# A change to a kernel

A Trainium2 kernel in raw Bass. Each change is traced through the code before it is run; then its result is given, and at the end why.

## The inputs

From the reference program:

~~~python
D_MODEL = 1024
BATCH = 1
SEQ = 512
DEPTH = 2
NORM_EPS = 1e-6
D_FF = 2816
D_MIX = D_MODEL
MLA_HEADS = 8
MLA_NOPE_DIM = 64
MLA_ROPE_DIM = 32
MLA_V_DIM = 64
MLA_QK_DIM = MLA_NOPE_DIM + MLA_ROPE_DIM
MLA_Q_RANK = 256
MLA_KV_RANK = 128
MLA_WIDTH = MLA_HEADS * MLA_V_DIM
ROPE_THETA = 10000.0
Q_BLOCK = 128
CONV_WIDTH = D_MIX // 4
CONV_KERNEL = 31
HY_WIDTH = D_MIX - MLA_WIDTH - CONV_WIDTH
HY_ORDER = 2
HY_SHORT_KERNEL = 3
HY_EMB_DIM = 33
HY_FILTER_DIM = 64
HY_FAST_DECAY_PCT = 0.3
HY_SLOW_DECAY_PCT = 1.5
HY_DECAY_TARGET = 1e-2
HY_FILTER_OUT = HY_ORDER * 2 * HY_WIDTH
IN_MLA_Q = MLA_Q_RANK
IN_MLA_KV = MLA_KV_RANK
IN_MLA_KPE = MLA_ROPE_DIM
IN_CONV = 2 * CONV_WIDTH
IN_HY = (HY_ORDER + 1) * HY_WIDTH
OFF_Q = 0
OFF_KV = OFF_Q + IN_MLA_Q
OFF_KPE = OFF_KV + IN_MLA_KV
OFF_CONV = OFF_KPE + IN_MLA_KPE
OFF_HY = OFF_CONV + IN_CONV
IN_COLS = OFF_HY + IN_HY
DEPTH_2 = 1
MEM_LEN = 256
HEAD_DIM = 64
NSA_HEADS = 16
NSA_KV_GROUPS = 4
CMP_LEN = 32
CMP_STRIDE = 16
def setup_inputs(seed=0):
    out = dict(first_inputs(seed))
    for name, value in second_inputs(seed + 1).items():
        if name != "x":
            out[name + "_2"] = value
    return out
def setup_inputs(seed=0):
    import zlib
    import numpy as np
    out = dict(_drawn_inputs(seed))
    spreads = {}
    factors = {'conv_ln_b': 2.895,
     'hy_filt_freq': 5.54,
     'g_mix_2': 3.128,
     'cmp_pos_k_2': 64.0,
     'cmp_pos_v_2': 64.0,
     'b_rg_a_2': 33.855,
     'b_rg_i_2': 8.0,
     'g_mem_2': 8.0,
     'g_mlp_2': 10.204,
     'g_final_2': 8.065,
     'conv_b_2': 3.632}
    for name, (base, spread) in spreads.items():
        noise = np.random.default_rng([zlib.crc32(name.encode()), seed]).standard_normal(out[name].shape)
        drawn = base * np.exp(spread * noise) if base else spread * noise
        out[name] = __import__('jax').numpy.asarray(drawn.astype(out[name].dtype))
    for name, factor in factors.items():
        out[name] = (out[name] * factor).astype(out[name].dtype)
    return out
~~~

## The kernel

This version passes the check below. Parts that the changes do not touch are left out, as marked.

~~~python
import math
from contextlib import ExitStack
import numpy as np
import concourse.bass as bass
from concourse import mybir
F32 = mybir.dt.float32
F32R = mybir.dt.float32r
I32 = mybir.dt.int32
ALU = mybir.AluOpType
ACT = mybir.ActivationFunctionType
AX = mybir.AxisListType
P = 128
T = 512
TB = T // P
D = 1024
# ... lines 16 to 20 left out
HEADS, NOPE, ROPE, VDIM = 8, 64, 32, 64
QK = NOPE + ROPE
# ... lines 23 to 25 left out
HYC = 256
HYF = 64
EMB = 33
MEM = 256
HEADS2, GROUPS = 16, 4
HD = 64
NCMP = (T - 32) // 16 + 1
XHEADS = 4
# ... lines 34 to 57 left out
def stream():
    first = {8: 0, 10: 0, 12: 0}
# ... lines 60 to 64 left out
        for part in parts:
# ... lines 66 to 97 left out
def build(nc, d):
# ... lines 99 to 101 left out
    with ctx:
# ... lines 103 to 105 left out
        K1 = 1024
        KB2 = T * 4
        X_AT, U_AT, RING_AT = 0, 16 * K1, 48 * K1
        H_AT = 96 * K1
        TMP_AT = 144 * K1
# ... lines 111 to 123 left out
        full = [place(f"full{i}", [P, T], F32, TMP_AT + (4 + i) * KB2) for i in range(3)]
        sg = [place(f"sg{i}", [P, T], F32, TMP_AT + (7 + i) * KB2) for i in range(2)]
# ... lines 126 to 130 left out
        ident = place("ident", [P, P], F32, at)
        ones = place("ones", [P, P], F32, at + 512)
        rot = place("rot", [P, P], F32, at + 1024)
        mx, nb, sums, e0, ri = (place(name, [P, 8, 4], F32, at + 1536 + 128 * k)
                                for k, name in enumerate(("mx", "nb", "sums", "e0", "ri")))
        assert at + 1536 + 5 * 128 <= 175 * K1
        R_AT = 175 * K1
        def mid(name, shape, at, dt=F32):
            return place(name, shape, dt, at)
# ... lines 140 to 162 left out
        fdif = mid("fdif", [P, TB, 2, HYC], U_AT + 24 * K1)
        idft = mid("idft", [P, 2, TB, T], U_AT)
        v_tok = mid("v_tok", [P, TB, HYC], U_AT + 16 * K1)
        y_spec = mid("y_spec", [P, TB, 2, HYC], U_AT + 20 * K1)
        prod = [mid(f"prod{i}", [P, 2, HYC], U_AT + (28 + 2 * i) * K1) for i in range(2)]
        qn = mid("qn", [P, 2, T], H_AT)
        kvn = mid("kvn", [P, 1, T], H_AT + 4 * K1)
        q_all = mid("q_all", [P, HEADS, T], H_AT + 6 * K1)
        k_all = mid("k_all", [P, HEADS, T], H_AT + 22 * K1)
        v_all = mid("v_all", [P, TB, T], H_AT + 38 * K1)
        kpe_r = mid("kpe_r", [P, T], H_AT + 46 * K1)
# ... lines 174 to 180 stand in the diff
        xpad = [mid(f"xpad{i}", [P, T + 3], H_AT + 8 * K1 + i * 2080) for i in range(2)]
        xc = [mid(f"xc{i}", [P, T], H_AT + (13 + 2 * i) * K1) for i in range(2)]
        rs = mid("rs", [P, T], H_AT + 17 * K1)
        isg = mid("isg", [P, T], H_AT + 19 * K1)
        th = mid("th", [P, T], H_AT + 21 * K1)
# ... lines 186 to 193 left out
        mem_t = mid("mem_t", [P, KC, MEM], H_AT)
        mem_hi = mid("mem_hi", [P, KC, MEM], H_AT + 8 * K1, F32R)
        mem_lo = mid("mem_lo", [P, KC, MEM], H_AT + 16 * K1, F32R)
        kx = mid("kx", [P, 2, MEM], H_AT + 24 * K1)
        vx = mid("vx", [P, 2, MEM], H_AT + 26 * K1)
        qx = mid("qx", [P, 2, T], H_AT + 28 * K1)
        ox = mid("ox", [P, 2, T], H_AT + 32 * K1)
# ... lines 201 to 207 stand in the diff
        c_raw = mid("c_raw", [P, 4, T], H_AT + 40 * K1)
        w_c1 = mid("w_c1", [P, 16, 256], U_AT)
        c_dup = mid("c_dup", [P, GROUPS, T], U_AT + 16 * K1)
# ... lines 211 to 219 stand in the diff
        cmask = mid("cmask", [P, TB, NCMP], TMP_AT + 3 * KB2 + 800)
        causal = mid("causal", [P, P], TMP_AT + 3 * KB2 + 1312)
        cos_c = mid("cos_c", [HD, 2, GROUPS * NCMP], TMP_AT + 8 * KB2 + 768)
        out_t = mid("out_t", [P, KC, T], H_AT)
        psum = ctx.enter_context(nc.psum_tensor("psum", [P, 8 * T], F32))
        banks = [psum[:, T * i:T * i + T] for i in range(8)]
        ring = banks[0:4]
        score = [psum[:, T * i:T * i + 2 * T].rearrange("p (b n) -> p b n", b=2) for i in (4, 2)]
        product = banks[0:2]
        turned = banks[6:8]
        def sem(name):
            return ctx.enter_context(nc.semaphore(name))
        w_loaded = [sem(f"w_loaded{i}") for i in range(RING)]
        w_hi_ready = sem("w_hi_ready")
        w_split = sem("w_split")
        gemm_done = sem("gemm_done")
        aux_done = sem("aux_done")
        taken = [sem(f"taken{i}") for i in range(4)]
        sq_ready = sem("sq_ready")
        sq_used = sem("sq_used")
        rinv_ready = sem("rinv_ready")
        u_full = sem("u_full")
        u_hi_ready = sem("u_hi_ready")
        u_ready = sem("u_ready")
        h_hi_ready = sem("h_hi_ready")
        h_ready = sem("h_ready")
        dve_link = sem("dve_link")
        vec_ready = sem("vec_ready")
        act_ready = sem("act_ready")
        rope_done = sem("rope_done")
# ... lines 250 to 257 stand in the diff
        small_in = sem("small_in")
        tables_in = sem("tables_in")
        out_ready = sem("out_ready")
        pool_tick = sem("pool_tick")
        act_tick = sem("act_tick")
        out_written = sem("out_written")
        block = ctx.enter_context(nc.Block())
        def col(name, layer, k, rows=P):
            c = places[(name, layer) if layer is not None else name] + k
            return cols[0:rows, c:c + 1]
        def wait_taken(eng, m, i=None):
            eng.wait_ge(taken[m % 4], at_turn(m // 4 + 1, 1, i))
        def weights(n, k):
# ... lines 271 to 331 stand in the diff
            sp.dma_start(cols[:, :], d["cols"]).then_inc(consts_in, 16)
            sp.dma_start(ident[:, :], d["ident"]).then_inc(consts_in, 16)
            n = 0
            for k, first, count in plan:
                src = d[f"w{k}"]
                def load(j, i=None):
                    slot = (n + j) % RING
                    if i is not None or n + j >= RING:
                        sp.wait_ge(w_split, at_turn(n + j - RING + 1, RING, i))
                    index = first + j if i is None else i * RING + (first + j)
# ... lines 342 to 358 left out
        def _(pool):
            n = 0
            for k, first, count in plan:
                def split(j, i=None):
# ... lines 363 to 367 left out
                    if i is not None:
                        pool.sem_inc(pool_tick, 1)
                    if i is not None or m >= SPLIT:
                        pool.wait_ge(gemm_done, at_turn(m - SPLIT + 1, RING, i))
                        if i is not None:
                            pool.sem_inc(pool_tick, 1)
# ... lines 374 to 387 left out
        def _(pe):
# ... lines 389 to 393 left out
            def multiply(n, out, k, rhs_hi, rhs_lo, i=None, ready=None):
                pe.wait_ge(w_split, at_turn(n + 1, RING, i))
                hi, lo = weights(n, k)
                for c in range(k):
# ... lines 398 to 401 left out
                    mm = pe.matmul(out, lo[:, c, :], rhs_hi(c), start=False, stop=(c == k - 1))
                mm.then_inc(gemm_done, 1)
# ... lines 404 to 429 left out
            def ffn(parts, per):
                for p, part in enumerate(parts):
                    def up(j, i):
                        ready = u_arrives if i is None and j == 0 and p == 0 else None
                        multiply(w.n + j, open_bank(w.m + j, i)[:, :], KC, lambda c: u_hi[:, c, :],
                                 lambda c: u_lo[:, c, :], i, ready)
                    looped(per * part, up)
                    def down(j, i):
                        ready = (lambda c: pe.wait_ge(h_ready, w.hid + c + 1)) if i is None and j == 0 else None
                        multiply(w.n + j, open_bank(w.m + j, i)[:, :], part, lambda c: h_hi[:, c, :],
                                 lambda c: h_lo[:, c, :], i, ready)
# ... lines 441 to 471 stand in the diff
                                    src = keep[:, b, P * c:P * c + P]
                                else:
# ... lines 474 to 505 stand in the diff
                out = open_bank(m)
                if m_raw is not None:
                    wait_taken(pe, m_raw)
                pe.matmul(out[0:rows, 0:cols_], rot[0:rows, 0:rows], raw, start=True,
                          stop=True).then_inc(aux_done, 1)
                w.rope += 1
            def mixer(layer):
# ... lines 513 to 518 left out
                for t in range(2):
                    pe.wait_ge(vec_ready, v0 + 1 + t)
                    mm = pe.matmul(out[:, :], ones[:, :], conv_acc[:, t, :], start=(t == 0), stop=(t == 1))
                mm.then_inc(aux_done, 1)
# ... lines 523 to 550 left out
                for o in range(2):
                    m = w.bank()
                    out = open_bank(m)
                    for t in range(TB):
                        pe.wait_ge(sq_ready, w.sq + 1)
                        for b in range(2):
                            mm = pe.matmul(out[:, 0:HYC], ones[:, :],
                                           f_abs[t % 2][:, HYC * b:HYC * b + HYC],
                                           start=(t == 0 and b == 0), stop=(t == TB - 1 and b == 1))
                        mm.then_inc(sq_used, 1)
# ... lines 561 to 564 left out
                for j in range(TB):
                    for part, src in ((0, fsum), (1, fdif)):
                        a, m = w.small()
                        out = open_bank(m)
                        for t in range(TB):
                            mm = pe.matmul(out[:, :], dft[:, part, t, P * j:P * j + P],
                                           src[:, t, :, :].rearrange("p o c -> p (o c)"),
                                           start=(t == 0), stop=(t == TB - 1))
                        mm.then_inc(aux_done, 1)
                w.vec += 10
                w.tables += 1
                for o in range(2):
# ... lines 577 to 580 left out
                    for t in range(TB):
                        a, m = w.small()
                        out = open_bank(m)
                        for c in range(2):
                            mm = pe.transpose(out[:, P * c:P * c + P], hy[:, 2 * o + c, P * t:P * t + P],
                                              ident[:, :])
                        mm.then_inc(aux_done, 1)
# ... lines 588 to 590 left out
                    for j in range(TB):
                        a, m = w.small()
                        out = open_bank(m)
                        for part in range(2):
                            for t in range(TB):
                                mm = pe.matmul(out[:, HYC * part:HYC * part + HYC],
                                               dft[:, part, t, P * j:P * j + P], v_tok[:, t, :],
                                               start=(t == 0), stop=(t == TB - 1), skip_group_check=True)
                        mm.then_inc(aux_done, 1)
                    if o == 0:
                        pe.wait_ge(tables_in, 16 * w.tables)
                    for c in range(2):
                        a, m = w.small()
                        out = open_bank(m)
                        for j in range(TB):
                            if c == 0:
                                pe.wait_ge(vec_ready, v0 + j + 1)
                            for part in range(2):
                                mm = pe.matmul(out[:, :], y_spec[:, j, part, P * c:P * c + P],
                                               idft[:, part, j, :], start=(j == 0 and part == 0),
                                               stop=(j == TB - 1 and part == 1))
                        mm.then_inc(aux_done, 1)
# ... lines 613 to 617 left out
                pe.wait_ge(u_full, w.full)
# ... lines 619 to 628 left out
                for h in range(HEADS + 1):
                    this = None
                    if h < HEADS:
                        a, m = w.small()
                        out = open_bank(m)
                        for c in range(2):
                            mm = pe.matmul(out[0:QK, :], w_qb[:, c, QK * h:QK * h + QK], qn[:, c, :],
                                           start=(c == 0), stop=(c == 1))
                        mm.then_inc(aux_done, 1)
# ... lines 638 to 689 left out
            for k in range(2):
# ... lines 691 to 694 left out
                for tc in range(2):
                    for c in range(KC):
                        for q, (a_, b_) in enumerate(((mem_hi, hi), (mem_lo, hi), (mem_hi, lo))):
                            mm = pe.matmul(out[:, P * tc:P * tc + P], a_[:, c, P * tc:P * tc + P], b_[:, c, :],
                                           start=(c == 0 and q == 0), stop=(c == KC - 1 and q == 2),
                                           skip_group_check=True)
# ... lines 701 to 705 left out
            for t in range(KC):
# ... lines 707 to 709 left out
                for c in range(2):
                    mm = pe.matmul(out[:, :], w_xo[:, c, P * t:P * t + P], ox[:, c, :], start=(c == 0),
                                   stop=(c == 1))
                mm.then_inc(aux_done, 1)
# ... lines 714 to 725 left out
            for k in range(4):
# ... lines 727 to 731 left out
                for t in range(TB):
                    mm = pe.transpose(out[:, P * t:P * t + P], sg[k % 2][:, P * t:P * t + P], ident[:, :])
                mm.then_inc(aux_done, 1)
# ... lines 735 to 739 left out
            for t in range(TB):
                mm = pe.transpose(out[:, 48 * t:48 * t + 48], sg[0][0:48, P * t:P * t + P], ident[0:48, 0:48])
            mm.then_inc(aux_done, 1)
            for k in range(4 + KC):
                of_u()
            for side in range(2):
# ... lines 746 to 750 left out
                for mh in range(2):
                    a, m = w.small()
                    out = open_bank(m)
                    for c in range(16):
                        mm = pe.matmul(out[:, 0:GROUPS * NCMP], w_c1[:, c, P * mh:P * mh + P],
                                       c_blk[:, c, :, :].rearrange("p g n -> p (g n)"), start=(c == 0),
                                       stop=(c == 15))
                    mm.then_inc(aux_done, 1)
# ... lines 759 to 763 left out
                if side == 0:
                    for mh in range(2):
                        mm = pe.matmul(out[0:HD, 0:GROUPS * NCMP], w_c2[:, mh, :], c_hid[:, mh, :],
                                       start=(mh == 0), stop=(mh == 1))
                    mm.then_inc(aux_done, 1)
                    rope_product(htmp[0][0:HD, 0:GROUPS * NCMP], HD, GROUPS * NCMP, m)
                else:
                    for g in range(GROUPS):
                        for mh in range(2):
                            mm = pe.matmul(out[0:NCMP, HD * g:HD * g + HD],
                                           c_hid[:, mh, NCMP * g:NCMP * g + NCMP], w_c2[:, mh, :],
                                           start=(mh == 0), stop=(mh == 1), skip_group_check=True)
                    mm.then_inc(aux_done, 1)
# ... lines 777 to 789 left out
        def _(act):
# ... lines 791 to 793 left out
            def take(dst, src, m, func=ACT.Copy, **kw):
                return act.activation(dst, src, func, **kw).then_inc(taken[m % 4], 1)
# ... lines 796 to 798 left out
            def to_high(dst):
                act.wait_ge(u_full, w.full + 1)
                act.activation(dst, full[w.split % 3][:, 0:dst.shape[-1]], ACT.Copy).then_inc(u_hi_ready, 1)
# ... lines 802 to 831 left out
            def ffn(parts, per):
                for part in parts:
                    def chunk(i, c):
                        if per == 2:
                            gate, up = 2 * c, 2 * c + 1
                            done(w.n + gate, i)
                            act.activation(sg[c % 2][:, :], ring[(w.m + gate) % 4][:, :], ACT.Silu)\
                               .then_inc(taken[(w.m + gate) % 4], 1)
# ... lines 840 to 846 left out
                        act.sem_inc(act_tick, 1)
# ... lines 848 to 850 left out
                    def turn(i):
                        for c in range(4 // per):
                            chunk(i, c)
                    looped(per * part, 4, turn)
                    w.n += per * part
                    w.m += per * part
                    w.hid += part
                    if per == 1:
                        w.act += part
# ... lines 860 to 877 stand in the diff
                            for b in range(2):
                                act.activation(keep[:, b, 0:n], sc[:, b, 0:n], ACT.Exp, bias=nb[:, j, b:b + 1],
                                               scale=u["scale"], accum_out=sums[:, j, b:b + 1])\
                                   .then_inc(exp_done, 1)
# ... lines 882 to 901 stand in the diff
                norm(x_tiles(), D, x_updated, high_tiles())
                for k in range(14):
                    n, m = w.gemm()
                    if k < 4:
                        done(n)
                        take(hm_q[:, k, :], ring[m % 4][:, :], m)
                    elif 6 <= k < 8:
# ... lines 909 to 997 left out
                act.wait_ge(o_taken, w.item)
# ... lines 999 to 1005 left out
            act.dma_start(cosq[0:QK, :].bitcast(I32), d["positions"]).then_inc(small_in, 16)
# ... lines 1007 to 1009 left out
            for layer in range(DEPTH):
                norm(x_tiles(), D, (lambda c: None) if layer == 0 else x_updated, high_tiles())
                ffn(PARTS, 2)
                if layer == 0:
                    act.wait_ge(vec_ready, w.vec + 1)
                    act.activation(sinq[0:QK, :], f_a[0:QK, :], ACT.Sin).then_inc(act_ready, 1)
                    act.wait_ge(vec_ready, w.vec + 2)
                    act.activation(cosq[0:QK, :], f_n[0:QK, :], ACT.Sin).then_inc(act_ready, 1)
# ... lines 1018 to 1023 left out
            u0 = w.full
            norm(x_tiles(), D, lambda c: act.wait_ge(u_full, u0 - KC + c + 1), high_tiles())
# ... lines 1026 to 1029 left out
            act.activation(lamt[:, 1, :], lamt[:, 0, :], ACT.Exp, scale=-1.0).then_inc(act_ready, 1)
# ... lines 1031 to 1121 left out
            for side in range(2):
# ... lines 1123 to 1126 left out
                if side == 0:
                    act.dma_start(cos_c[:, :, :], d["cos_c"]).then_inc(small_in, 16)
                    act.dma_start(cmask[:, :, :], d["cmask"]).then_inc(small_in, 16)
# ... lines 1130 to 1145 left out
            act.wait_ge(o_taken, w.item)
# ... lines 1147 to 1155 left out
        def _(dve):
            w = Walk()
            links = [0]
            def step(ins):
                links[0] += 1
                ins.then_inc(dve_link, 1)
                return links[0]
            def link(ins):
                dve.wait_ge(dve_link, step(ins))
# ... lines 1165 to 1171 left out
            def norm(srcs, gains, outs=None, lows=None, highs=None, size=T, signal=None):
# ... lines 1173 to 1175 left out
                if w.full:
                    dve.wait_ge(u_full, w.full)
                dve.reciprocal(rinv[:, 0:size], std[:, 0:size]).then_inc(rinv_ready, 1)
# ... lines 1179 to 1207 left out
            def add_to_x(scale):
                def turn(i):
# ... lines 1210 to 1219 left out
            def ffn(parts, per):
                for part in parts:
                    def chunk(i, c):
                        if per == 2:
                            gate, up = w.m + 2 * c, w.m + 2 * c + 1
                            wait_taken(dve, gate, i)
# ... lines 1226 to 1241 left out
                    def turn(i):
# ... lines 1243 to 1258 left out
            def rotate(raw, outs, cos, sin, rows, cols_, m_raw):
# ... lines 1260 to 1267 left out
                dve.tensor_tensor(t2, ring[m % 4][0:rows, 0:cols_], sin, ALU.mult)\
                   .then_inc(taken[m % 4], 1)
                dve.wait_ge(dve_link, links[0])
                wait_taken(dve, m)
                for k, (out, r0) in enumerate(outs):
                    r1 = r0 + out.shape[0]
                    ins = dve.tensor_tensor(out, sq[0][r0:r1, 0:cols_], sq[1][r0:r1, 0:cols_], ALU.add)
                    if k == len(outs) - 1:
                        ins.then_inc(rope_done, 1)
# ... lines 1277 to 1284 stand in the diff
                        sc = score[s % 2]
                        dve.wait_ge(s_full, k + 1)
                        if u["kind"] == "plain":
                            link(dve.tensor_reduce(mx[:, j, 0:1], sc[:, 0, 0:n], AX.X, ALU.max))
                            dve.tensor_scalar(nb[:, j, 0:1], mx[:, j, 0:1], -u["scale"], None, ALU.mult)\
                               .then_inc(s_max, 1)
                        elif u["kind"] == "pair":
                            edge = sc[:, :, n - P:n]
                            link(dve.tensor_tensor(edge, edge, causal[:, :].unsqueeze(1).broadcast_to([P, 2, P]),
                                                   ALU.add))
                            link(dve.tensor_reduce(mx[:, j, 0:2], sc[:, :, 0:n], AX.X, ALU.max))
                            step(dve.tensor_scalar(nb[:, j, 0:1], mx[:, j, 0:1], -u["scale"], None, ALU.mult))
# ... lines 1297 to 1364 stand in the diff
                norm_x("g_mix", layer)
                w.n += 4
                w.m += 4
                for t in range(2):
                    n, m = w.gemm()
# ... lines 1370 to 1372 left out
                step(dve.memset(conv_pad[:, :, 0:TAPS // 2], 0.0))
                step(dve.memset(conv_pad[:, :, PADW - TAPS // 2:PADW], 0.0))
# ... lines 1375 to 1390 left out
                for tap in range(TAPS):
                    for t in range(2):
                        dve.wait_ge(dve_link, links[0] - (1 if 0 < tap < TAPS - 1 else 0))
# ... lines 1394 to 1397 left out
                        else:
                            ins = dve.scalar_tensor_tensor(conv_acc[:, t, :], src, c("conv_w", TAPS * t + tap),
# ... lines 1400 to 1407 left out
                for t in range(2):
                    ins = arrived(dve.scalar_tensor_tensor(conv_c[:, t, :], ring[m % 4][:, :], -1.0 / CONVC,
                                                           conv_acc[:, t, :], ALU.mult, ALU.add))
                dve.wait_ge(vec_ready, w.vec)
                dve.sem_inc(taken[m % 4], 1)
# ... lines 1413 to 1415 left out
                dve.wait_ge(u_full, w.full)
                dve.reciprocal(rinv[:, :], std[:, :]).then_inc(rinv_ready, 1)
# ... lines 1418 to 1467 left out
                dve.wait_ge(dve_link, links[0])
                w.vec += 1
                dve.sem_inc(vec_ready, 1)
                for o in range(2):
                    w.aux += TB
                    w.m += TB
                    for j in range(TB):
# ... lines 1475 to 1482 left out
                        dve.wait_ge(dve_link, links[0])
# ... lines 1484 to 1489 left out
                    dve.wait_ge(dve_link, links[0])
# ... lines 1491 to 1570 left out
            for t in range(KC):
# ... lines 1572 to 1576 left out
                for k in range(1, 4):
                    ins = dve.scalar_tensor_tensor(acc[:, :], src[:, k:k + T], col("conv_w2", None, 4 * t + k),
# ... lines 1579 to 1711 left out
    cc, sc = tables(np.arange(NCMP) * 16 + 31, HD)
# ... lines 1713 to 1737 left out
        gate, up, down = (a[f"{name}_w_{x}"][i] for x in ("gate", "up", "down"))
        first = 0
        for part in PARTS:
# ... lines 1741 to 1756 left out
    q, kc, vc, ks, vs, kw, vw, ng, xr, gr, qx, mg = (z[:, s:e] for s, e in zip(ends[:-1], ends[1:]))
# ... lines 1758 to 1766 left out
    first = 0
    for part in PARTS2:
# ... lines 1769 to 1788 left out
    inv = f(1.0) / (f(10000.0) ** (np.arange(0, ROPE, 2, dtype=f) / f(ROPE)))
# ... lines 1790 to 1828 left out
~~~

## The check

Each version is built for the chip and then run in the instruction-level simulator with its race detector on. The run must end, and the outputs must be finite and agree with the reference within bounds. A version can fail by a data race, a semaphore race, a deadlock, NaN or inf, wrong values, a read of memory that it has not written, or a refusal by the build. The simulator fills memory that was never written with NaN and refuses most reads of bytes that still belong to an earlier tile.

## Change 1, to the kernel above

~~~diff
--- before.py
+++ after.py
@@ -174,7 +174,6 @@
         w_qb = mid("w_qb", [P, 2, HEADS * QK], U_AT)
         w_kvb = mid("w_kvb", [P, 2, T], U_AT + 6 * K1)
         pt = [mid(f"pt{i}", [P, 1, TB, P], U_AT + 2 * i * K1) for i in range(2)]
-        y_tok1 = mid("y_tok1", [P, TB, T], U_AT + 16 * K1)
         y2 = mid("y2", [P, KC, T], R_AT)
         gm0 = mid("gm0", [P, KC, T], R_AT + 16 * K1)
         w_ra = mid("w_ra", [P, 2, KC, P], H_AT)
@@ -201,7 +200,6 @@
         w_xo = mid("w_xo", [P, 2, D], H_AT + 36 * K1)
         gm2 = [mid(f"gm2{i}", [P, T], H_AT + (44 + 2 * i) * K1) for i in range(2)]
         ptx = [mid(f"ptx{i}", [P, 1, TB, P], R_AT + (16 + 2 * i) * K1) for i in range(2)]
-        y_tokx = mid("y_tokx", [P, TB, XHEADS * HD], R_AT + 20 * K1)
         q2 = mid("q2", [P, KC, T], H_AT)
         k2 = mid("k2", [P, 2, GROUPS, T], H_AT + 16 * K1)
         v2 = mid("v2", [P, 2, TB, 2, P], H_AT + 32 * K1)
@@ -211,9 +209,8 @@
         c_blk = mid("c_blk", [P, 16, GROUPS, NCMP], U_AT + 24 * K1)
         c_hid = mid("c_hid", [P, 2, GROUPS * NCMP], TMP_AT + 7 * KB2)
         w_c2 = mid("w_c2", [P, 2, HD], TMP_AT + 8 * KB2)
-        prob2 = [mid(f"prob2{i}", [P, 2, T], U_AT + 4 * i * K1) for i in range(3)]
+        prob2 = [mid(f"prob2{i}", [P, 2, T], U_AT + 4 * i * K1) for i in range(4)]
         pt2 = [mid(f"pt2{i}", [P, 2, TB, P], H_AT + (40 + 4 * i) * K1) for i in range(2)]
-        y_tok2 = mid("y_tok2", [P, TB, D], U_AT + 16 * K1)
         k_cmp = mid("k_cmp", [P, GROUPS, NCMP], TMP_AT + 2 * KB2)
         v_cmp = mid("v_cmp", [NCMP, GROUPS, HD], TMP_AT + 2 * KB2 + 512)
         gates = mid("gates", [P, TB, 48], TMP_AT + 3 * KB2)
@@ -250,8 +247,10 @@
         s_full = sem("s_full")
         s_max = sem("s_max")
         exp_done = sem("exp_done")
+        p_norm = sem("p_norm")
         t_full = sem("t_full")
         t_taken = sem("t_taken")
+        pv_done = sem("pv_done")
         o_full = sem("o_full")
         o_taken = sem("o_taken")
         consts_in = sem("consts_in")
@@ -271,61 +270,45 @@
             hi = w_hi[n % SPLIT][:, 0:k * P].rearrange("p (k n) -> p k n", n=P)
             lo = w_lo[n % SPLIT][:, 0:k * P].rearrange("p (k n) -> p k n", n=P)
             return hi, lo
+        KEEP = [full[0], full[1], full[2], sg[0]]
+        def unit(**kw):
+            kw["rows"] = slice(HD * (kw["head"] % 2), HD * (kw["head"] % 2) + HD)
+            kw["closes"] = kw["head"] % 2 == 1 and kw["i"] == TB - 1
+            kw["opens"] = kw["head"] % 2 == 0 and (kw["i"] is None or kw["i"] == 0 and kw["kind"] == "plain")
+            kw["chunks"] = [(t, NCMP) for t in range(TB)] if kw["kind"] == "cmp" else \
+                [(c, P) for c in range(kw["n"] // P)]
+            return kw
         def mla_units():
-            return [dict(i=i, kind="plain", scale=QK ** -0.5, n=T, keep=full, pt=pt,
+            return [unit(head=h, i=i, kind="plain", scale=QK ** -0.5, n=T, keep=KEEP, pt=pt,
                          qk=[(0, q_all[0:QK, h, P * i:P * i + P], k_all[0:QK, h, :])],
-                         v=[[(v_all[:, j, VDIM * h:VDIM * h + VDIM]) for j in range(TB)]],
-                         out=y_tok1[:, i, VDIM * h:VDIM * h + VDIM], tokens=y_tok1,
-                         closes=h // 2 if h % 2 and i == TB - 1 else None)
+                         v=[[v_all[:, j, VDIM * h:VDIM * h + VDIM] for j in range(TB)]])
                     for h in range(HEADS) for i in range(TB)]
         def cross_units():
-            return [dict(i=i, kind="plain", scale=HD ** -0.5, n=MEM, keep=full, pt=ptx,
+            return [unit(head=h, i=i, kind="plain", scale=HD ** -0.5, n=MEM, keep=KEEP, pt=ptx,
                          qk=[(0, qx[HD * (h % 2):HD * (h % 2) + HD, h // 2, P * i:P * i + P],
                               kx[HD * (h % 2):HD * (h % 2) + HD, h // 2, :])],
-                         v=[[(vx[:, j, HD * h:HD * h + HD]) for j in range(MEM // P)]],
-                         out=y_tokx[:, i, HD * h:HD * h + HD], tokens=y_tokx,
-                         closes=h // 2 if h % 2 and i == TB - 1 else None)
+                         v=[[vx[:, j, HD * h:HD * h + HD] for j in range(MEM // P)]])
                     for h in range(XHEADS) for i in range(TB)]
         def nsa_units():
             out = []
-            per = HEADS2 // GROUPS
-            for g in range(GROUPS):
-                heads = range(per * g, per * g + per)
-                def q(h, i):
-                    return q2[HD * (h % 2):HD * (h % 2) + HD, h // 2, P * i:P * i + P]
+            for h in range(HEADS2):
+                g = h // (HEADS2 // GROUPS)
+                r = slice(HD * (h % 2), HD * (h % 2) + HD)
+                q = [q2[r, h // 2, P * i:P * i + P] for i in range(TB)]
+                out.append(unit(head=h, i=None, kind="cmp", scale=HD ** -0.5, n=NCMP, keep=prob2, pt=pt2,
+                                qk=[(i, q[i], k_cmp[r, g, :]) for i in range(TB)], v=[v_cmp[:, g, :]],
+                                gate=gates[:, :, 3 * h]))
                 for i in range(TB):
-                    out.append(dict(i=i, kind="cmp", scale=HD ** -0.5, n=NCMP, keep=prob2, pt=pt2,
-                                    qk=[(h % per, q(h, i), k_cmp[HD * (h % 2):HD * (h % 2) + HD, g, :])
-                                        for h in heads],
-                                    v=[v_cmp[:, g, :]],
-                                    gate=gates[:, i, 3 * per * g:3 * per * (g + 1)]
-                                    .rearrange("p (h b k) -> p b h k", b=2, k=3)[:, :, :, 0],
-                                    out=y_tok2[:, i, HD * per * g:HD * per * (g + 1)]
-                                    .rearrange("p (h b c) -> p b h c", b=2, c=HD), tokens=y_tok2, closes=None))
-                for h in heads:
-                    for i in range(TB):
-                        n = P * (i + 1)
-                        r = HD * (h % 2)
-                        out.append(dict(i=i, kind="pair", scale=HD ** -0.5, n=n, keep=prob2, pt=pt2,
-                                        qk=[(b, q(h, i), k2[r:r + HD, b, g, 0:n]) for b in range(2)],
-                                        v=[[v2[:, b, j, g // 2, HD * (g % 2):HD * (g % 2) + HD]
-                                            for j in range(i + 1)] for b in range(2)],
-                                        gate=gates[:, i, 3 * h + 1:3 * h + 3],
-                                        out=y_tok2[:, i, HD * h:HD * h + HD], tokens=y_tok2,
-                                        closes=h // 2 if h % 2 and i == TB - 1 else None))
+                    n = P * (i + 1)
+                    out.append(unit(head=h, i=i, kind="pair", scale=HD ** -0.5, n=n, keep=prob2, pt=pt2,
+                                    qk=[(b, q[i], k2[r, b, g, 0:n]) for b in range(2)],
+                                    v=[[v2[:, b, j, g // 2, HD * (g % 2):HD * (g % 2) + HD]
+                                        for j in range(i + 1)] for b in range(2)],
+                                    gate=gates[:, i, 3 * h + 1:3 * h + 3]))
             return out
         def parts_of(units, s):
-            return sum(2 if u["kind"] == "pair" else 1 for u in units[0:max(s, 0)])
-        def items_of(units):
-            order = []
-            for s in range(len(units) + 6):
-                if 0 <= s - 3 < len(units):
-                    order.append(("product", s - 3))
-                if 0 <= s - 5 < len(units) and units[s - 5]["closes"] is not None:
-                    order.append(("turn", s - 5))
-            return {item: k for k, item in enumerate(order)}
-        def chunks(u):
-            return [(c, NCMP) for c in range(4)] if u["kind"] == "cmp" else [(c, P) for c in range(u["n"] // P)]
+            return sum(len(u["v"]) for u in units[0:max(s, 0)])
+        TURN, VALUES = 3, 4
         @block.sync
         def _(sp):
             sp.dma_start(x[:, :, :], d["xt"]).then_inc(consts_in, 16)
@@ -441,31 +424,28 @@
                     looped(8, down)
                     w.hid += part
             def attention(units):
-                u0, p0, i0 = w.unit, w.part, w.item
-                items = items_of(units)
+                u0, p0 = w.unit, w.part
                 for m in range(w.m - 4, w.m):
                     wait_taken(pe, m)
-                for s in range(len(units) + 6):
+                for s in range(len(units) + VALUES):
                     if s < len(units):
-                        u, k = units[s], u0 + s
-                        if k >= 2 and s >= 2:
+                        u = units[s]
+                        if s >= 2:
                             pe.wait_ge(exp_done, p0 + parts_of(units, s - 1))
                         for b, q, key in u["qk"]:
-                            if u["kind"] == "cmp":
-                                out = score[s % 2][:, b % 2, NCMP * (b // 2):NCMP * (b // 2) + NCMP]
-                            else:
-                                out = score[s % 2][:, b, 0:u["n"]]
+                            out = score[s % 2][:, 0, NCMP * b:NCMP * b + NCMP] if u["kind"] == "cmp" else \
+                                score[s % 2][:, b, 0:u["n"]]
                             mm = pe.matmul(out, q, key, start=True, stop=True, skip_group_check=True)
                         mm.then_inc(s_full, 1)
-                    if 0 <= s - 2 < len(units):
-                        u, k = units[s - 2], u0 + s - 2
-                        p = p0 + parts_of(units, s - 2)
+                    if 0 <= s - TURN < len(units):
+                        u, k = units[s - TURN], u0 + s - TURN
+                        p = p0 + parts_of(units, s - TURN)
+                        keep = u["keep"][k % 4]
                         for b in range(len(u["v"])):
-                            pe.wait_ge(exp_done, p + b + 1)
+                            pe.wait_ge(p_norm, p + b + 1)
                             if p + b >= 2:
                                 pe.wait_ge(t_taken, p + b - 1)
-                            for c, rows in chunks(u):
-                                keep = u["keep"][k % 3]
+                            for c, rows in u["chunks"]:
                                 if u["kind"] == "plain":
                                     src = keep[:, P * c:P * c + P]
                                 elif u["kind"] == "pair":
@@ -474,32 +454,29 @@
                                     src = keep[:, 0, NCMP * c:NCMP * c + NCMP]
                                 mm = pe.transpose(turned[(p + b) % 2][0:rows, P * c:P * c + P], src, ident[:, :])
                             mm.then_inc(t_full, 1)
-                    if 0 <= s - 3 < len(units):
-                        u, k = units[s - 3], u0 + s - 3
-                        item = i0 + items["product", s - 3]
-                        pe.wait_ge(t_taken, p0 + parts_of(units, s - 2))
-                        if item >= 2:
-                            pe.wait_ge(o_taken, item - 1)
-                        for b, values in enumerate(u["v"]):
-                            for c, rows in chunks(u):
-                                if u["kind"] == "cmp":
-                                    at_, v, first, last = HD * c, values, True, True
-                                else:
-                                    at_, v, first, last = HD * b, values[c], c == 0, c == len(values) - 1
-                                mm = pe.matmul(product[item % 2][:, at_:at_ + HD], u["pt"][k % 2][0:rows, b, c, :],
-                                               v, start=first, stop=last, skip_group_check=True)
-                        mm.then_inc(o_full, 1)
-                    if ("turn", s - 5) in items:
-                        u = units[s - 5]
-                        item = i0 + items["turn", s - 5]
-                        pe.wait_ge(o_taken, max(i0 + items["product", s - 5] + 1, item - 1))
-                        for t in range(TB):
-                            mm = pe.transpose(product[item % 2][:, P * t:P * t + P],
-                                              u["tokens"][:, t, P * u["closes"]:P * u["closes"] + P], ident[:, :])
-                        mm.then_inc(o_full, 1)
+                    if s >= VALUES:
+                        u, k = units[s - VALUES], u0 + s - VALUES
+                        buf = u["pt"][k % 2]
+                        out = product[w.item % 2][u["rows"], :]
+                        pe.wait_ge(t_taken, p0 + parts_of(units, s - VALUES + 1))
+                        if u["opens"] and w.item >= 2:
+                            pe.wait_ge(o_taken, w.item - 1)
+                        if u["kind"] == "cmp":
+                            mm = pe.matmul(out, u["v"][0], buf[0:NCMP, 0, :, :].rearrange("p c q -> p (c q)"),
+                                           start=True, stop=False, skip_group_check=True)
+                        else:
+                            for b, values in enumerate(u["v"]):
+                                for c, rows in u["chunks"]:
+                                    mm = pe.matmul(out[:, P * u["i"]:P * u["i"] + P], values[c], buf[:, b, c, :],
+                                                   start=(u["kind"] == "plain" and c == 0),
+                                                   stop=(b == len(u["v"]) - 1 and c == len(values) - 1),
+                                                   skip_group_check=True)
+                        mm.then_inc(pv_done, 1)
+                        if u["closes"]:
+                            pe.sem_inc(o_full, 1)
+                            w.item += 1
                 w.unit += len(units)
                 w.part += parts_of(units, len(units))
-                w.item += len(items)
                 pe.wait_ge(o_taken, w.item)
             def rope_product(raw, rows, cols_, m_raw):
                 a, m = w.small()
@@ -860,18 +837,17 @@
                     w.n += 8
                     w.m += 8
             def attention(units):
-                u0, p0, i0 = w.unit, w.part, w.item
-                items = items_of(units)
-                for s in range(len(units) + 2):
+                u0, p0 = w.unit, w.part
+                for s in range(len(units) + TURN):
                     if s < len(units):
                         u, k = units[s], u0 + s
                         n, j = u["n"], k % 8
-                        keep, sc = u["keep"][k % 3], score[s % 2]
+                        keep, sc = u["keep"][k % 4], score[s % 2]
                         act.wait_ge(s_max, k + 1)
-                        if s >= 3:
-                            act.wait_ge(t_full, p0 + parts_of(units, s - 2))
+                        if s >= 4:
+                            act.wait_ge(t_full, p0 + parts_of(units, s - 3))
                         if u["kind"] == "cmp":
-                            flat = keep[:, 0, 0:4 * NCMP]
+                            flat = keep[:, 0, 0:TB * NCMP]
                             act.activation(flat, flat, ACT.Exp, scale=u["scale"]).then_inc(exp_done, 1)
                         elif u["kind"] == "pair":
                             act.activation(e0[:, j, 0:1], nb[:, j, 1:2], ACT.Exp).then_inc(act_tick, 1)
@@ -882,20 +858,20 @@
                         else:
                             act.activation(keep[:, 0:n], sc[:, 0, 0:n], ACT.Exp, bias=nb[:, j, 0:1],
                                            scale=u["scale"], accum_out=sums[:, j, 0:1]).then_inc(exp_done, 1)
-                    if 0 <= s - 2 < len(units):
-                        u, k = units[s - 2], u0 + s - 2
-                        p = p0 + parts_of(units, s - 2)
+                    if s >= TURN:
+                        u, k = units[s - TURN], u0 + s - TURN
+                        p = p0 + parts_of(units, s - TURN)
+                        if k >= 2:
+                            act.wait_ge(pv_done, k - 1)
                         for b in range(len(u["v"])):
                             act.wait_ge(t_full, p + b + 1)
-                            if s >= 4 and b == 0:
-                                act.wait_ge(o_full, i0 + items["product", s - 4] + 1)
-                            nch, rows = len(chunks(u)), chunks(u)[0][1]
+                            nch, rows = len(u["chunks"]), u["chunks"][0][1]
                             act.activation(u["pt"][k % 2][0:rows, b, 0:nch, :],
                                            turned[(p + b) % 2][0:rows, 0:P * nch]
                                            .rearrange("p (c q) -> p c q", q=P), ACT.Copy).then_inc(t_taken, 1)
                 w.unit += len(units)
                 w.part += parts_of(units, len(units))
-                w.item += len(items)
+                w.item += sum(u["closes"] for u in units)
             def small_done(a):
                 act.wait_ge(aux_done, a + 1)
             def mixer(layer):
@@ -1277,8 +1253,7 @@
                 w.rope += 1
             def attention(units, take_tile):
                 u0, p0, i0 = w.unit, w.part, w.item
-                items = items_of(units)
-                for s in range(len(units) + 7):
+                for s in range(len(units) + VALUES + 1):
                     if s < len(units):
                         u, k = units[s], u0 + s
                         j, n = k % 8, u["n"]
@@ -1297,68 +1272,47 @@
                             dve.tensor_scalar(nb[:, j, 1:2], mx[:, j, 1:2], col("padfloor", None, u["i"]),
                                               -u["scale"], ALU.max, ALU.mult).then_inc(s_max, 1)
                         else:
-                            four = sc[:, :, 0:2 * NCMP].rearrange("p b (h n) -> p b h n", n=NCMP)
-                            mask = cmask[:, u["i"], :].unsqueeze(1).unsqueeze(1).broadcast_to([P, 2, 2, NCMP])
-                            peak = mx[:, j, :].rearrange("p (b h) -> p b h", b=2)
-                            link(dve.tensor_tensor(four, four, mask, ALU.add))
-                            link(dve.tensor_reduce(peak, four, AX.X, ALU.max))
+                            rows_ = sc[:, 0, 0:TB * NCMP].rearrange("p (t n) -> p t n", n=NCMP)
+                            link(dve.tensor_tensor(rows_, rows_, cmask[:, :, :], ALU.add))
+                            link(dve.tensor_reduce(mx[:, j, :], rows_, AX.X, ALU.max))
                             link(dve.tensor_scalar(mx[:, j, :], mx[:, j, :], FLOOR, None, ALU.max))
-                            if s >= 3:
-                                dve.wait_ge(t_full, p0 + parts_of(units, s - 2))
-                            dve.tensor_tensor(u["keep"][k % 3][:, 0, 0:4 * NCMP]
-                                              .rearrange("p (b h n) -> p b h n", b=2, n=NCMP), four,
-                                              peak.unsqueeze(3).broadcast_to([P, 2, 2, NCMP]),
+                            if s >= 4:
+                                dve.wait_ge(t_full, p0 + parts_of(units, s - 3))
+                            dve.tensor_tensor(u["keep"][k % 4][:, 0, 0:TB * NCMP]
+                                              .rearrange("p (t n) -> p t n", n=NCMP), rows_,
+                                              mx[:, j, :].unsqueeze(2).broadcast_to([P, TB, NCMP]),
                                               ALU.subtract).then_inc(s_max, 1)
                     if 0 <= s - 1 < len(units):
                         u, k = units[s - 1], u0 + s - 1
                         j, n = k % 8, u["n"]
+                        keep = u["keep"][k % 4]
                         dve.wait_ge(exp_done, p0 + parts_of(units, s))
                         if u["kind"] == "plain":
-                            step(dve.reciprocal(ri[:, j, 0:1], sums[:, j, 0:1]))
+                            link(dve.reciprocal(ri[:, j, 0:1], sums[:, j, 0:1]))
+                            dve.tensor_scalar(keep[:, 0:n], keep[:, 0:n], ri[:, j, 0:1], None, ALU.mult)\
+                               .then_inc(p_norm, 1)
                         elif u["kind"] == "pair":
                             link(dve.scalar_tensor_tensor(sums[:, j, 1:2], e0[:, j, 0:1],
                                                           col("npad", None, u["i"]), sums[:, j, 1:2],
                                                           ALU.mult, ALU.add))
                             link(dve.reciprocal(ri[:, j, 0:2], sums[:, j, 0:2]))
-                            step(dve.tensor_tensor(ri[:, j, 0:2], ri[:, j, 0:2], u["gate"], ALU.mult))
+                            for b in range(2):
+                                dve.tensor_scalar(keep[:, b, 0:n], keep[:, b, 0:n], ri[:, j, b:b + 1],
+                                                  u["gate"][:, b:b + 1], ALU.mult, ALU.mult).then_inc(p_norm, 1)
                         else:
-                            link(dve.tensor_reduce(sums[:, j, :], u["keep"][k % 3][:, 0, 0:4 * NCMP]
-                                                   .rearrange("p (h n) -> p h n", n=NCMP), AX.X, ALU.add))
+                            rows_ = keep[:, 0, 0:TB * NCMP].rearrange("p (t n) -> p t n", n=NCMP)
+                            link(dve.tensor_reduce(sums[:, j, :], rows_, AX.X, ALU.add))
                             link(dve.tensor_scalar(sums[:, j, :], sums[:, j, :], 1e-30, None, ALU.max))
                             link(dve.reciprocal(ri[:, j, :], sums[:, j, :]))
-                            inv = ri[:, j, :].rearrange("p (b h) -> p b h", b=2)
-                            step(dve.tensor_tensor(inv, inv, u["gate"], ALU.mult))
-                        u["scaled"] = links[0]
-                    if 0 <= s - 4 < len(units):
-                        u, k = units[s - 4], u0 + s - 4
-                        j = k % 8
-                        item = i0 + items["product", s - 4]
-                        o = product[item % 2]
-                        dve.wait_ge(o_full, item + 1)
-                        dve.wait_ge(dve_link, u["scaled"])
-                        if item:
-                            dve.wait_ge(o_taken, item)
-                        if u["kind"] == "plain":
-                            dve.tensor_scalar(u["out"], o[:, 0:HD], ri[:, j, 0:1], None, ALU.mult)\
-                               .then_inc(o_taken, 1)
-                        elif u["kind"] == "pair":
-                            link(dve.scalar_tensor_tensor(u["out"], o[:, 0:HD], ri[:, j, 0:1], u["out"],
-                                                          ALU.mult, ALU.add))
-                            dve.scalar_tensor_tensor(u["out"], o[:, HD:2 * HD], ri[:, j, 1:2], u["out"],
-                                                     ALU.mult, ALU.add).then_inc(o_taken, 1)
-                        else:
-                            inv = ri[:, j, :].rearrange("p (b h) -> p b h", b=2)
-                            dve.tensor_tensor(u["out"], o[:, 0:4 * HD]
-                                              .rearrange("p (b h c) -> p b h c", b=2, c=HD),
-                                              inv.unsqueeze(3).broadcast_to([P, 2, 2, HD]), ALU.mult)\
-                               .then_inc(o_taken, 1)
-                    if ("turn", s - 6) in items:
-                        item = i0 + items["turn", s - 6]
-                        dve.wait_ge(o_full, item + 1)
-                        take_tile(units[s - 6]["closes"], product[item % 2][:, :]).then_inc(o_taken, 1)
+                            link(dve.tensor_tensor(ri[:, j, :], ri[:, j, :], u["gate"], ALU.mult))
+                            dve.tensor_tensor(rows_, rows_, ri[:, j, :].unsqueeze(2).broadcast_to([P, TB, NCMP]),
+                                              ALU.mult).then_inc(p_norm, 1)
+                    if s > VALUES and units[s - VALUES - 1]["closes"]:
+                        dve.wait_ge(o_full, w.item + 1)
+                        take_tile(w.item - i0, product[w.item % 2][:, :]).then_inc(o_taken, 1)
+                        w.item += 1
                 w.unit += len(units)
                 w.part += parts_of(units, len(units))
-                w.item += len(items)
             def mixer(layer):
                 def c(name, k, rows=P):
                     return col(name, layer, k, rows)
~~~

### Trace

1. The hunks in order.
- Hunks 1 and 2 remove `y_tok1` and `y_tokx`.
- Hunk 3 grows `prob2` from 3 to 4 buffers at `U_AT + 4*i*K1` and removes `y_tok2`.
- Hunk 4 adds the semaphores `p_norm` and `pv_done`.
- Hunk 5 adds `KEEP` (four buffers, `sg[0]` new) and `unit()` with `rows`, `opens`, `closes`, `chunks`. It makes one `cmp` unit per head, drops `items_of` and sets `TURN, VALUES = 3, 4`.
- Hunk 6 (PE): `cmp` scores go to one bank, transposes move to step s-3, wait on `p_norm` and use `keep[k % 4]`.
- Hunk 7 (PE): the value matmul swaps operands and writes `product[w.item % 2][u["rows"], :]`. It increments `pv_done`, and `pe.sem_inc(o_full, 1)` follows a closing unit. The turn transposes are gone.
- Hunks 8 and 9 (ACT): `keep[k % 4]`, a shifted `t_full` wait, and the `pt` copy waits on `pv_done`.
- Hunks 10 and 11 (DVE): `keep` is normalised in place with `p_norm`, the scaling of products is removed, and `take_tile` waits on `o_full`.

2. Space and first writers. `prob2[3]` covers U_AT+12 KiB to U_AT+16 KiB (2×512×4 bytes) and ends where the removed `y_tok2` began; `c_dup` starts at that byte, so the two do not overlap. `sg[0]` is [P, T] like `full`, and ACT's Exp writes `keep[:, 0:n]` before DVE or PE reads it. Part of its earlier use in `ffn` is in lines left out.

3. Reuse of `keep` with four slots. Unit s uses the buffer of unit s-4, whose last reader is the PE transpose. ACT waits `t_full >= p0 + parts_of(units, s - 3)` for s >= 4, which counts the parts of units 0..s-4. For MLA with p0=0, s=4 waits for 1 and s=31 waits for 28. PE transposes unit s-4 at its step s-1, so the count is reachable. The DVE `cmp` write into `keep` carries the same wait. The slot is free when written.

4. Reuse of `score[s % 2]`. PE waits `exp_done >= p0 + parts_of(units, s - 1)` for s >= 2, the parts of units 0..s-2. For a `cmp` unit the last PSUM reader is DVE's subtract, which raises `s_max` before the Exp that raises `exp_done`. The four `cmp` matmuls write 31 columns each of `score[..][:, 0, ...]`, each with `start=True, stop=True`; nothing accumulates, so cleared bits do no harm. `cmask` is [P, TB, NCMP], matching `rows_`.

5. `p_norm` counts. A plain unit gives one increment, a pair two, a `cmp` unit one, and `len(u["v"])` is 1, 2 and 1. PE's `wait_ge(p_norm, p + b + 1)` therefore names part b of that unit. Each increment is attached to the DVE instruction that writes `keep`. `ri` is written through `link` before it serves as pointer scalar. Both pointer scalars in the pair case, `ri` and `gates`, are F32. This step finds nothing wrong.

6. `turned` and `pt`. PE waits `t_taken >= p + b - 1` before reusing `turned[(p + b) % 2]`. ACT's write of `pt[k % 2]` must follow the value matmuls of unit k-2. `pv_done` rises once per unit, so unit k-2 brings it to k-1, and `act.wait_ge(pv_done, k - 1)` matches. It is attached by `mm.then_inc(pv_done, 1)`. PE runs those matmuls at loop step (k-u0)+2, before transposing unit k at step (k-u0)+3.

7. Deadlock check on MLA. PE step 3 needs `exp_done >= 2` and `p_norm >= 1`; ACT gives the first at its step 1, DVE the second at its step 1. PE step 4 needs `t_taken >= 1`, given at ACT step 3 after `t_full >= 1`. Unit 7 closes item 0 at PE step 11; DVE waits for `o_full >= 1` at its step 12, after `s_full >= 13`, which PE raises at step 12. Item 2 opens at unit 16, PE step 20, needing `o_taken >= 1`. DVE loops to s = len+4 and reaches unit len-1. ACT adds `sum(closes)` = 4, equal to PE's count. No cycle appears.

8. Accumulation flags in `product`. Even heads write partitions 0-63, odd heads 64-127, so they use different quadrants. For plain units, `start` at c == 0 clears bits after the previous i block has finished, and its data stays. For NSA, the `cmp` matmul has `start=True` and writes all 512 columns from `buf[0:NCMP, 0, :, :]`, shape [31, 512], with `v_cmp[:, g, :]` [31, 64]. The pair matmuls then add with `start=False` onto set bits. The gates are folded into the probabilities, so the sum is cmp plus both branches. Whether the builder accepts `stop=False` followed by several `stop=True` is not shown; `skip_group_check=True` is passed on each.

9. The signal that frees `product` for DVE. The removed code had `mm.then_inc(o_full, 1)` on the last matmul or transpose. The new code reads `mm.then_inc(pv_done, 1)` and then `pe.sem_inc(o_full, 1)`, with no wait on `pv_done` between them. DVE reads `dve.wait_ge(o_full, w.item + 1)` and then `take_tile(..., product[w.item % 2][:, :])`. Does `o_full` mean that the matmul has finished? The Trainium skill, "PSUM — Partial Sum Buffer", states that a semaphore operation run by the sequencer waits only for earlier instructions to be dispatched, so it can fire while the matmul is in flight, and that an engine-attached increment signals completion. `o_full` alone orders nothing.

10. Does another wait close the gap? DVE never waits on `pv_done`. For item 0 of MLA, DVE at step 12 has already passed `wait_ge(s_full, 13)`, attached to the score matmul of unit 12, issued after the value matmuls of step 11. The Trainium skill states on that same page that matmuls complete in program order, so on that reading items 0 to 2 are covered. For the last item, unit 31, PE runs the value matmuls at step 35 and DVE takes at step 36. There `s < len(units)` and `s - 1 < len(units)` both fail. DVE's latest waits are `s_full >= 32` (PE step 31) and `exp_done >= 32`, and its wait on `o_taken` went with the removed block. Nothing completed after PE step 35 reaches DVE before it reads bank 1. PE's write of `product[1][64:128, 384:512]` and DVE's read are unordered.

11. Remaining place. The trailing `pe.wait_ge(o_taken, w.item)` and ACT's `wait_ge(o_taken, w.item)` use 4 after MLA, and DVE's `take_tile` gives four attached increments. Each wait value on `o_full` is met by one PE increment in program order, so the count is unambiguous; the fault lies in the memory access.

12. Weighing. Counts, slots and flags close. The unattached `o_full` increment leaves the read of `product` by `take_tile` unordered against the last value matmul, at the latest for the final item of the first MLA attention, on every schedule. The forecast is a data race on PSUM between PE's value matmul and DVE's `take_tile`.

Verdict before the run: it fails with a data race (chance of passing: 10 in 100).

### Result

The version failed with a data race.

~~~text
PsumBankConflict: PSUM bank conflict (core 0): DVE READ(psum) and the earlier PE WRITE(psum) both use PSUM bank 1, partitions 64-95, and nothing orders them: the earlier instruction is PE instruction #2435 and engine DVE is only synchronized with PE instructions through #2427.
Prior Instruction I-5560 :  PE Matmult out=[dt.float32@psum_set+263040:[[4096, 64], [1, 128]]] in=[dt.float32@pt1_123_set+384:[[512, 128], [1, 128]], dt.float32@v_all_118_set+1984:[[2048, 128], [1, 64]]] start_tensor_calc=False stop_tensor_calc=True tile_size=(128, 64) tile_position=(0, 64)  update:S[pv_done]++1
Current Instruction I-19728 : DVE TensorCopy wait:S[o_full]>=4 out=[dt.float32@y_mla_87_set+1536:[[2048, 128], [1, 512]]] in=[dt.float32@psum_set+512:[[4096, 128], [1, 512]]]  update:S[o_taken]++1
~~~

## Trying a fix

Steps 9 and 10 found this fault. PE #2435 updates only `pv_done` while writing bank 1, partitions 64-95; DVE's TensorCopy waits `o_full` >= 4 and is synchronized through #2427. The `o_full` increment needs the matmul's completion before it.

~~~diff
--- before.py
+++ after.py
@@ -474,4 +474,5 @@
                         mm.then_inc(pv_done, 1)
                         if u["closes"]:
+                            pe.wait_ge(pv_done, k + 1)
                             pe.sem_inc(o_full, 1)
                             w.item += 1
~~~

`pv_done` rises once per unit, so `k + 1` names the closing unit's last matmul, already issued; the wait cannot block for good. `o_full` then follows completion, and PE's next `pv_done` increment follows the wait. `dve.wait_ge(vec_ready, w.vec)` before `dve.sem_inc` is the same idiom. The risk lies in later code that the first fault hid: the cross and NSA attentions, `sg[0]` and `prob2[3]` beside left-out lines, and the accumulation flags. Chance of passing: 82 in 100.

The patched version passed the check.

The run confirms that waiting `pv_done` at `k + 1` before `pe.sem_inc(o_full, 1)` cures the fault in the simulator; the patched version was not run on a chip. What it gives up is an overlap: at each closing unit PE waits for its last value matmul before it issues anything further. DVE could instead wait on `pv_done` just before `take_tile`. The patched version keeps every other hunk, and they passed together; no run tested one of them alone.

## Why change 1 failed

The Trainium skill, "PSUM — Partial Sum Buffer", gives the rule: an increment attached to the matmul signals its completion, while a standalone increment that the sequencer runs can fire with the matmul still in flight. Before the change `mm.then_inc(o_full, 1)` protected these lines. A chip can be harmed too, if the read overlaps the matmul: by the same page, an overlap in one bank and quadrant raises `PSUM_COLLISION` and colliding reads return wrong data (not run).

The trace in hindsight. Steps 9 and 10 decided it. Step 9's "`o_full` alone orders nothing" is false as written. The increment follows PE's `wait_ge(t_taken, ...)`, so it passes on the completed transposes of unit 31. This fits #2427, eight instructions before the write and far later than the score matmul behind `s_full >= 32`. The increment orders none of the value matmuls issued after those transposes, so the conclusion of step 9 stands. The message bears out step 10's reading: the conflict reported is at `o_full>=4`, and items 0 to 2 passed before it. The patched version leaves the matmul flags and `KEEP` untouched and passed, which settles for the build and the simulator the doubt of step 8 about `stop=False` and that of step 2, which rested on left-out lines for `sg[0]`.

To carry over. When a change replaces `mm.then_inc(sem, 1)` on a matmul by a standalone `pe.sem_inc`, check that PE waits for that matmul's completion before the increment, or that the reader of the PSUM bank still waits on an increment attached to that matmul or a later one. Run the last trip of the pipeline by hand, since no later matmul covers the gap there.
